# A change to a kernel

A Trainium2 kernel in raw Bass. Each change is traced through the code before it is run; then its result is given, and at the end why.

## The inputs

From the reference program:

~~~python
D_MODEL = 1024
BATCH = 1
SEQ = 256
DEPTH = 2
HEAD_DIM = 64
ATTN_SCALE = HEAD_DIM ** -0.5
ROPE_THETA = 10000.0
Q_BLOCK = 128
NEG_INF = -1e30
NORM_EPS = 1e-6
A_HEADS = D_MODEL // (4 * HEAD_DIM)
A_KV_HEADS = max(1, A_HEADS // 2)
A_WINDOW = 128
B_HEADS = D_MODEL // (4 * HEAD_DIM)
B_KV_HEADS = 1
CMP_STRIDE = 16
CMP_LEN = 2 * CMP_STRIDE
CMP_HIDDEN = 4 * HEAD_DIM
SLC_LEN = 64
SLC_TOPK = 16
NSA_WINDOW = 512
SLC_FORCED_SCORE = 1e9
C_HEAD_DIM = 128
C_HEADS = D_MODEL // (2 * C_HEAD_DIM)
CONV_WIDTH = 4
GDN_CHUNK = 64
D_FF_RAW = -(-8 * D_MODEL // 3)
D_FF = -(-D_FF_RAW // 256) * 256
A_Q = A_HEADS * HEAD_DIM
A_KV = A_KV_HEADS * HEAD_DIM
B_Q = B_HEADS * HEAD_DIM
B_KV = B_KV_HEADS * HEAD_DIM
B_GATES = 3 * B_HEADS
C_QK = C_HEADS * C_HEAD_DIM
MIX_WIDTH = A_Q + B_Q + C_QK
IN_SPLITS = (A_Q, A_KV, A_KV, B_Q, B_KV, B_KV, B_KV, B_KV, B_KV, B_KV, B_GATES, 3 * C_QK, C_QK, C_HEADS, C_HEADS)
IN_WIDTH = sum(IN_SPLITS)
N_HEADS = 16
A_HEADS_2 = 8
def setup_inputs(seed=0):
    out = dict(first_inputs(seed))
    for name, value in second_inputs(seed + 1).items():
        if name != "x":
            out[name + "_2"] = value
    return out
def setup_inputs(seed=0):
    import zlib
    import numpy as np
    out = dict(_drawn_inputs(seed))
    spreads = {}
    factors = {'attn_sinks': 5.828,
     'cmp_pe_k': 8.0,
     'cmp_pe_v': 3.861,
     'idx_k_norm_2': 3.211,
     'ffn_norm_2': 2.752,
     'conv_b_2': 2.769,
     'final_norm_2': 2.835}
    for name, (base, spread) in spreads.items():
        noise = np.random.default_rng([zlib.crc32(name.encode()), seed]).standard_normal(out[name].shape)
        drawn = base * np.exp(spread * noise) if base else spread * noise
        out[name] = jnp.asarray(drawn.astype(out[name].dtype))
    for name, factor in factors.items():
        out[name] = (out[name] * factor).astype(out[name].dtype)
    return out
~~~

## The kernel

This version passes the check below. Parts that the changes do not touch are left out, as marked.

~~~python
import concourse.bass as bass
from concourse import mybir
from contextlib import ExitStack
F32 = mybir.dt.float32
F32R = mybir.dt.float32r
ALU = mybir.AluOpType
ACT = mybir.ActivationFunctionType
AX = mybir.AxisListType
P = 128
S = 256
QT = S // P
D = 1024
KT = D // P
# ... lines 14 to 18 left out
CH = 512
HALF = KT * CH // 2
# ... lines 21 to 23 left out
ADA_FIRST = 2 * D // CH
SLOTS = 3
# ... lines 26 to 49 left out
CNW = 2782
# ... lines 51 to 53 left out
        self.eng, self.sem, self.n = eng, sem, 0
# ... lines 55 to 62 left out
def hybrid_then_mixture(nc, xT, c, vec1, vec2, consts, dist, table, ada, w_mix, w_tok, w_cmp, w_out, w_gu, w_dn,
# ... lines 64 to 66 left out
    halves = []
    count = dict(chunk=0, event=0, tile=0)
# ... lines 69 to 122 left out
    def halves_before(m):
        return 6 * (m // ADA_L) + m % ADA_L - ADA_FIRST
# ... lines 125 to 136 left out
    with ctx:
        def sb(name, shape):
            return ctx.enter_context(nc.sbuf_tensor(name, shape, F32))
        def sem(name):
            return ctx.enter_context(nc.semaphore(name))
        first_byte = (nc.sbuf_base + 31) // 32 * 32
        ring = sb("ring", [P, SLOTS, KT * CH])
# ... lines 144 to 147 left out
        sizes = dict(ring=4 * SLOTS * KT * CH, h=4 * KT * S, mix=4 * KT * S, lg=4 * DEPTH * NG * S)
# ... lines 149 to 151 left out
        cn = sb("cn", [P, CNW])
# ... lines 153 to 177 left out
        w_lo = split_part("w_lo", "ring", 0, SLOTS, KT * CH)
# ... lines 179 to 181 left out
        w_hi = split_part("w_hi", "arena", 6656, AHEAD, HALF)
# ... lines 183 to 214 left out
        cmp_part = view(5632, CH)
# ... lines 216 to 232 left out
        acc = view(18432, 2, CH)
        ada_late = view(19008, KT, CH)
# ... lines 235 to 244 left out
        bank = ctx.enter_context(nc.psum_tensor("bank", [P, 8, 512], F32))
# ... lines 246 to 255 left out
        def const(name):
            at, n = CN[name]
            return cn[:, at:at + n]
        ident = const("ident")
        upper = const("upper")
        def over(ap, n):
            return ap.rearrange("p (a m) -> p a m", a=1).to_broadcast([ap.shape[0], n, ap.shape[1]])
        def along(ap, n):
            return ap.rearrange("p (m a) -> p m a", a=1).to_broadcast([ap.shape[0], ap.shape[1], n])
# ... lines 265 to 270 stand in the diff
        slot_in = [sem(f"slot_in{s}") for s in range(SLOTS)]
        gemm_ready = sem("gemm_ready")
        gemm_freed = sem("gemm_freed")
        c_ready = sem("c_ready")
        late_sq = sem("late_sq")
        late_added = sem("late_added")
# ... lines 277 to 295 left out
        w_hi_ready = sem("w_hi_ready")
        w_lo_ready = sem("w_lo_ready")
# ... lines 298 to 368 left out
        def stage(name, us, logits_at=None):
            stages[name] = (len(units), len(units) + len(us))
            for i, U in enumerate(us):
# ... lines 372 to 375 left out
        LO, HI = slice(0, HD), slice(HD, P)
        def hybrid_units(l):
            us = []
            for qt in range(QT):
                qs, w = slice(qt * P, qt * P + P), P * (qt + 1)
                rows = [(0, LO), (1, LO), (0, HI), (1, HI)]
                us.append(dict(
                    q=[rot[r, t, qs] for t, r in rows], k=[rot[r, 2, 0:w] for _, r in rows], w=w,
                    bias=over(const("causal0") if qt == 0 else const("band1"), NG), sink=vec(l, "sink"),
# ... lines 385 to 390 left out
            for qt in range(QT):
                qs, w = slice(qt * P, qt * P + P), P * (qt + 1)
                causal = over(const("causal0") if qt == 0 else const("causal1"), NG)
                cm = const("cmp_mask")[:, qt * N_CMP:(qt + 1) * N_CMP]
                cval = const("cmp_valid")[:, qt * N_CMP:(qt + 1) * N_CMP]
# ... lines 396 to 411 left out
        def biased_units(q0, k0, v0, groups, bset, g0, sel, step=2):
            us = []
            for g in range(groups):
                for qt in range(QT):
                    qs, w = slice(qt * P, qt * P + P), P * (qt + 1)
# ... lines 417 to 444 left out
        def _(sp):
            sp.dma_start(c_in[:, :], c).then_inc(c_loaded, 16)
            def load(n, src, size):
# ... lines 448 to 450 left out
                sp.dma_start(ring[:, n % SLOTS, 0:size], src).then_inc(slot_in[n % SLOTS], 16)
            def load_phase(name, src, per_chunk, size):
# ... lines 453 to 455 left out
                for j in range(min(SLOTS, chunks)):
                    load(n0 + j, src[j], size)
                if turns > 1:
                    with sp.Fori(0, turns) as i:
                        for j in range(SLOTS):
                            sp.wait_ge(gemm_ready, i * (SLOTS * per_chunk) + e0 + per_chunk * (j + 1))
                            sp.dma_start(ring[:, (n0 + j) % SLOTS, 0:size].rearrange("p (a n) -> p a n", a=1),
                                         src[bass.ds(i * SLOTS + SLOTS + j, 1)].rearrange("a p n -> p a n"))\
                                .then_inc(slot_in[(n0 + j) % SLOTS], 16)
                    done = SLOTS * (turns + 1)
                else:
                    done = min(SLOTS, chunks)
                for j in range(done, chunks):
                    load(n0 + j, src[j], size)
            full = KT * CH
            def load_ada(m):
                load(ada_at[m], ada[m], full)
            for l in range(L1):
                if l == 0:
                    for dst, src in ((dist_sb[:, :, :], dist), (table_sb[:, :], table)):
                        sp.dma_start(dst, src).then_inc(tables_in, 16)
                    load_ada(0)
                    load_ada(1)
                    for dst, src in ((x[:, :, :], xT), (cn[:, 0:CN_FIRST], consts[:, 0:CN_FIRST]),
                                     (v1[:, :, 0:V1_FIRST], vec1[:, :, 0:V1_FIRST])):
                        sp.dma_start(dst, src).then_inc(first_in, 16)
                    for m in range(2, ADA_FIRST):
                        load_ada(m)
                m = ADA_L * l + ADA_FIRST
                for j, at in enumerate(phases[f"conv{l}"]["at"]):
                    if l == j == 0:
                        kind, value = chunk_end[at - SLOTS]
                        sp.wait_ge(acc_ready, value)
                        sp.dma_start(ring[:, at % SLOTS, 0:HALF], w_mix[0][0][:, 0:HALF]).then_inc(half_in_first, 16)
                        sp.dma_start(ring[:, at % SLOTS, HALF:2 * HALF], w_mix[0][0][:, HALF:2 * HALF])\
# ... lines 491 to 493 left out
                    if l == 0 and j == 1:
                        for dst, src in ((cn[:, CN_FIRST:CNW], consts[:, CN_FIRST:CNW]),
                                         (v1[:, :, V1_FIRST:V1W], vec1[:, :, V1_FIRST:V1W])):
                            sp.dma_start(dst, src).then_inc(consts_in, 16)
                load(phases[f"tok{l}"]["n0"], w_tok[l], KT * TOKW)
                for j, at in enumerate(phases[f"in{l}"]["at"]):
# ... lines 500 to 531 left out
        def _(pe):
# ... lines 533 to 542 left out
            def split_half(u, cols):
                n, part, size, _ = halves[u]
                hi = w_hi[:, u % AHEAD, 0:size].rearrange("p (k n) -> p k n", n=cols)
                lo = w_lo[:, n % SLOTS, part * size:(part + 1) * size].rearrange("p (k n) -> p k n", n=cols)
                return hi, lo
            def half_in(u):
                pe.wait_ge(w_lo_ready, u + 1)
# ... lines 550 to 554 left out
            def channel_tile(out, w, col, src, k0=0, ks=KT):
                (wh, wl), (xh, xl) = w, src
                for k in range(ks):
                    last = three(out, (wh[:, k, col:col + P], wl[:, k, col:col + P]), (xh[:, k0 + k, :], xl[:, k0 + k, :]),
                                 k0 + k == 0, k0 + k == KT - 1)
                return last
            def normalised(first):
                def wait(k):
                    pe.wait_ge(h_ready, first + k + 1)
                return wait
# ... lines 565 to 570 stand in the diff
                        last = three(bank[:, m, 0:S], (wh[:, k, cs], wl[:, k, cs]), (xh[:, k, :], xl[:, k, :]),
                                     k == 0, k == KT - 1)
                        if k == KT - 1:
                            last.then_inc(gemm_ready, 1)
            def token_tile(out, w, lo, hi, src, qt, k0=0, ks=KT):
                (wh, wl), (xh, xl) = w, src
                qs = slice(qt * P, qt * P + P)
                for k in range(ks):
                    last = three(out, (xh[:, k0 + k, qs], xl[:, k0 + k, qs]), (wh[:, k, lo:hi], wl[:, k, lo:hi]),
                                 k0 + k == 0, k0 + k == KT - 1)
                return last
# ... lines 582 to 588 stand in the diff
                        first_tiles(w, src, ready)
                        continue
                    for m in range(2):
                        t = j + 2 * part + m
                        tile_free(name, t)
                        channel_tile(bank[:, (first_bank + t) % 4, 0:S], w, m * P, src).then_inc(gemm_ready, 1)
            def tokens_chunk(name, nn, j, first_bank=0, parts=(0, 1)):
                for part in parts:
                    u = phases[name]["u0"] + 2 * nn + part
                    half_in(u)
                    w = split_half(u, CH // 2)
                    for qt in range(QT):
                        if part == 0:
                            tile_free(name, j + qt)
                        last = token_tile(bank[:, (first_bank + j + qt) % 4, CH // 2 * part:CH // 2 * (part + 1)], w, 0, CH // 2,
# ... lines 604 to 606 left out
            def norm_sums(n):
                for k in range(KT):
# ... lines 609 to 612 left out
                            pe.wait_ge(sq_added, added.index(n) + 1)
                        else:
                            pe.wait_ge(sq_ready, sq_before[n] + k - 2)
                    elif k % 2 == 0:
                        pe.wait_ge(sq_ready, sq_before[n] + k // 2 + 1)
# ... lines 618 to 626 stand in the diff
                for k in range(KT):
                    rows = slice(32 * (k % 4), 32 * (k % 4) + 32)
                    last = nc.tensor.matmul(bank[rows, ada_bank(m), :], c_wide[:, k, :], w[:, k, :],
                                            start=k < 4, stop=k >= 4, tile_position=(0, 32 * (k % 4)))
                last.then_inc(rows_ready, 2)
            def half_dots(m, half):
# ... lines 633 to 637 left out
                w = ring[:, ada_at[m] % SLOTS, :].rearrange("p (k n) -> p k n", k=KT)
                for k in range(KT):
                    rows = slice(32 * (k % 4), 32 * (k % 4) + 32)
# ... lines 641 to 643 left out
            def modulations(m0, m1):
                for m in range(m0, m1):
                    pe.wait_ge(acc_ready, m + 1)
                    for t in range(4):
                        at = MOD_COL + 4 * m + t
                        if ada_at[m] is not None:
                            sums_m, ones = acc[:, m % 2, :], const("pick")[:, 0:1]
                        else:
                            sums_m, ones = late_sums[:, m % 2, :], const("ones")[:, 0:1]
                        last = nc.tensor.matmul(bank[:, 7, at:at + 1], sums_m[:, t * P:t * P + P], ones,
                                                start=True, stop=True)
                    last.then_inc(mod_ready, 1)
# ... lines 656 to 666 left out
                    last = nc.tensor.matmul(bank[:, U["bank"] + s // 2, (s % 2) * S:(s % 2) * S + U["w"]],
                                            U["q"][s], U["k"][s], start=True, stop=True)
# ... lines 669 to 694 left out
            def group(l, j, srcs):
# ... lines 696 to 699 left out
                for i, src in enumerate(srcs):
                    last = nc.tensor.transpose(bank[:, GROUP_BANKS[j], i * P:i * P + P], src, ident)
# ... lines 702 to 706 left out
            def rotate(l, t):
# ... lines 708 to 712 left out
                nc.tensor.matmul(bank[:, 4 + t % 2, 0:S], const("rot"), raw[:, t, :], start=True, stop=True)\
# ... lines 714 to 722 left out
            def input_columns(l, ready):
                conv_name, name, src = f"conv{l}", f"in{l}", (hi_T, h_lo)
                columns_chunk(conv_name, 0, 0, src, ready)
                columns_chunk(conv_name, 1, 4, src)
                columns_chunk(conv_name, 2, 8, src, parts=(0,))
# ... lines 728 to 730 left out
                columns_chunk(conv_name, 2, 8, src, parts=(1,))
                for qt in range(QT):
                    tile_free(f"tok{l}", qt)
                for part in range(2):
                    u = phases[f"tok{l}"]["u0"] + part
                    half_in(u)
                    for qt in range(QT):
                        last = token_tile(bank[:, qt, 0:TOKW], split_half(u, TOKW), 0, TOKW, src, qt,
# ... lines 739 to 742 left out
                columns_chunk(name, 0, 0, src, first_bank=2, parts=(0,))
                token_major(l, 2)
                columns_chunk(name, 0, 0, src, first_bank=2, parts=(1,))
                rotate(l, 0)
                rotate(l, 1)
                columns_chunk(name, 1, 4, src, first_bank=2, parts=(0,))
                rotate(l, 2)
                rotate(l, 3)
                columns_chunk(name, 1, 4, src, first_bank=2, parts=(1,))
# ... lines 752 to 756 left out
            def mixing(l):
                m = ADA_L * l + ADA_FIRST
                u0 = stages[f"hybrid{l}"][0]
                pe.wait_ge(xpe_ready, 2 * (l + 1))
                for kv in range(2):
                    nn = phases[f"cmp{l}"]["n0"] + kv
                    chunk_in(nn)
                    w = ring[:, nn % SLOTS, :].rearrange("p (k n) -> p k n", k=CMP_PAIRS)
                    for k in range(CMP_PAIRS):
                        rows = slice(32 * (k % 4), 32 * (k % 4) + 32)
# ... lines 767 to 776 left out
                for j, srcs in enumerate(lists):
# ... lines 778 to 799 left out
                for lv in range(LEVELS):
# ... lines 801 to 810 left out
                    if lv:
                        modulations(m + lv - 1, m + lv)
# ... lines 813 to 869 left out
            def out_half(l, half, k0, k1):
                ph = phases[f"out{l}"]
                half_in(ph["u0"] + half)
                wh, wl = split_half(ph["u0"] + half, CH // 2)
                for m in range(2):
                    cs = slice(m * P, m * P + P)
# ... lines 876 to 882 left out
            def up(name, first, m_next=None):
                ph = phases[name]
                u0, t0 = ph["u0"], ph["t0"]
                def one(j, split, free):
                    for part in range(2):
                        pe.wait_ge(w_lo_ready, split + part)
                        w = split_half(u0 + 2 * j + part, CH // 2)
# ... lines 890 to 902 left out
                if m_next:
                    turn(0, 2)
                    modulations(m_next - 1, m_next)
# ... lines 906 to 908 left out
                for j in range(SLOTS * turns, 11):
                    if m_next and j == SLOTS * turns:
                        modulations(m_next, m_next + 1)
                    one(j, u0 + 2 * j + 1, t0 + 4 * j - 3)
            def down(name, done):
                ph = phases[name]
                def part_sum(j, part):
                    u = ph["u0"] + 2 * j + part
                    half_in(u)
# ... lines 918 to 923 left out
                def next_modulation(j):
                    if name == "dn0" and j in NEXT_ADA:
# ... lines 926 to 928 left out
                        modulations(m, m + NEXT_ADA.count(j))
                pe.wait_ge(hidden_ready, done - 5)
# ... lines 931 to 933 left out
                pe.wait_ge(hidden_ready, done)
# ... lines 935 to 944 left out
                last = nc.tensor.matmul(bank[0:16, a, 0:BIAS_W], table_sb[:, :], dist_sb[:, a, :], start=True, stop=True)
            last.then_inc(tab_ready, 1)
            pe.wait_ge(c_ready, 1)
            ada_dots(0)
            ada_dots(1)
            pe.wait_ge(first_in, 16 * 3)
# ... lines 951 to 959 stand in the diff
                    pe.wait_ge(mod_read, 4)
                    norm_sums(n)
                    stream_on(4)
                pe.wait_ge(tab_copied, 2)
                m = ADA_L * l + ADA_FIRST
# ... lines 965 to 967 left out
                stream_on(4)
# ... lines 969 to 971 left out
            def woven_halves(t0, h0):
                def taken(tiles):
                    pe.wait_ge(gemm_freed, t0 + tiles)
                def columns_half(i, j):
                    half_in(h0 + i)
                    w = split_half(h0 + i, CH // 2)
# ... lines 978 to 980 left out
                def tokens_half(i, j):
                    part = i % 2
                    half_in(h0 + i)
                    w = split_half(h0 + i, CH // 2)
                    for qt in range(QT):
                        if part == 0:
                            taken(j + qt - 2)
                        last = token_tile(bank[:, WOVEN[(j + qt) % 3], CH // 2 * part:CH // 2 * (part + 1)], w, 0, CH // 2,
# ... lines 989 to 992 left out
            def out_part(l, half, k0, k1, tiles=(0, 1)):
                out = phases[f"o{l}"]
                half_in(out["u0"] + half)
                wh, wl = split_half(out["u0"] + half, CH // 2)
                for m in tiles:
# ... lines 998 to 1000 left out
                    cs = slice(m * P, m * P + P)
# ... lines 1002 to 1006 left out
            def sum_late_squares(l):
                w = (2 - l) * S
                for slot, added, squares in ((0, 5, 0), (3, 0, 7), (2, 0, 8)):
# ... lines 1010 to 1013 left out
                    last = nc.tensor.matmul(bank[:, 6, 0:w], const("ones"), late_squares[:, slot, 0:w],
                                            start=(slot == 0), stop=(slot == 2))
                last.then_inc(late_ssq, 1)
            def turn_rows(l):
                pe.wait_ge(row_ready, l + 1)
                for qt in range(QT):
                    last = nc.tensor.matmul(bank[:, 5, qt:qt + 1], rstd[0:1, qt * P:qt * P + P], const("ones")[0:1, 0:1],
# ... lines 1021 to 1033 left out
            def even_layer(first):
# ... lines 1035 to 1038 left out
                half_in(h0)
                first_tiles(split_half(h0, CH // 2), (hi_T, h_lo), normalised(first))
                sum_late_squares(0)
                columns_half(1, 2)
                for part in range(2):
                    half_in(h0 + 2 + part)
# ... lines 1045 to 1058 left out
                nc.tensor.matmul(bank[:, 6, 0:S], const("halves"), tmp[:, 0, :], start=True, stop=True)\
# ... lines 1060 to 1132 left out
            def odd_layer(first):
# ... lines 1134 to 1137 left out
                half_in(ph["u0"])
                first_tiles(split_half(ph["u0"], CH // 2), (hi_T, h_lo), normalised(first))
# ... lines 1140 to 1202 left out
            for l, woven_layer in enumerate((even_layer, odd_layer)):
                woven_layer(norm_end[n] - KT)
                norm_sums(n + 1)
                stream_on(4)
# ... lines 1207 to 1211 left out
        def _(act):
            ch = Chain(act, act_chain)
            def norm_squares(n):
                ph = phases[norm_input[n]] if norm_input[n] else None
                for j in range(4):
                    if ph:
# ... lines 1218 to 1221 left out
                        if j == 3 and n in added:
                            nc.scalar.activation(std[:, 0:1], const("eps"), ACT.Sqrt)
# ... lines 1224 to 1231 left out
                nc.scalar.activation(std[:, :], bank[:, 7, 0:S], ACT.Sqrt, bias=const("eps"), scale=1.0 / D)\
# ... lines 1233 to 1235 left out
            def norm_high(n, shift=None):
                for k in range(KT):
                    act.wait_ge(hn_ready, KT * split_norms.index(n) + k + 1)
                    if shift is None:
                        ins = nc.scalar.activation(hi_T[:, k, :], h[:, k, :], ACT.Copy)
                    else:
                        ins = nc.scalar.activation(hi_T[:, k, :], h[:, k, :], ACT.Identity, bias=shift[:, k:k + 1])
                    ins.then_inc(h_hi_ready, 1)
            def high(u, turn=None, late_now=False):
                if u >= len(halves) or (u in late and not late_now):
                    return
                n, part, size, _ = halves[u]
# ... lines 1248 to 1253 stand in the diff
                    used = halves[u - AHEAD][3]
                    act.wait_ge(gemm_ready, used if turn is None else turn * (4 * SLOTS) + used)
                nc.scalar.activation(w_hi[:, u % AHEAD, 0:size], ring[:, slot, part * size:(part + 1) * size], ACT.Copy)\
                    .then_inc(w_hi_ready, 1)
            def late_high(l, u0, u1):
                for u in range(u0, u1):
                    high(phases[f"out{l}"]["u0"] + u, late_now=True)
            def ada_rows(m):
# ... lines 1262 to 1264 left out
                nc.scalar.activation(acc[:, m % 2, :], bank[:, ada_bank(m), :], ACT.Copy).then_inc(acc_ready, 1)
            def ada_half(m, half):
# ... lines 1267 to 1269 left out
                nc.scalar.activation(acc[:, m % 2, half * S:half * S + S], bank[:, 7, 0:S], ACT.Copy)\
                    .then_inc(acc_ready if half else half_copied, 1)
            def take(name, j, dst, src, func=ACT.Copy):
                act.wait_ge(gemm_ready, phases[name]["tile_event"][j])
                nc.scalar.activation(dst, src, func).then_inc(gemm_freed, 1)
# ... lines 1275 to 1283 left out
            def copy_pt(u):
# ... lines 1285 to 1287 left out
                for kt, m in key_tiles(u):
                    last = nc.scalar.activation(pT[0:m, u % 2, kt, :], bank[0:m, 4 + kt, :], ACT.Copy)
                last.then_inc(pt_ready, 1)
            def take_conv(l, t):
                act.wait_ge(gemm_ready, phases[f"conv{l}"]["tile_event"][t])
                nc.scalar.activation(conv_in[:, t, 3:3 + S], bank[:, t % 4, 0:S], ACT.Copy)
                nc.scalar.activation(conv[:, t, :], bank[:, t % 4, 0:S], ACT.Copy,
# ... lines 1295 to 1297 left out
            def rows_of(l, part):
                for cc in range(2):
                    j, b = 2 * part + cc, 4 + cc
                    act.wait_ge(gt_ready, 15 * l + j + 1)
                    if part < 2:
# ... lines 1303 to 1306 left out
                        nc.scalar.activation(tok[:, part, GH * cc:GH * cc + GH, :], four(bank[:, b, :]), ACT.Copy)\
                            .then_inc(gt_copied, 1)
                    else:
                        for i in range(GH):
                            at = 160 + GH * cc + i
                            last = nc.scalar.activation(vb[:, GH * cc + i, :], bank[:, b, i * P:i * P + P], ACT.Copy,
                                                        scale=small[:, at:at + 1])
                        last.then_inc(gt_copied, 1)
            def input_columns(l):
# ... lines 1316 to 1351 left out
                nc.scalar.activation(small[:, 128:144], small[:, 128:144], ACT.Sqrt, bias=const("eps")).then_inc(g_fun, 1)
# ... lines 1353 to 1360 left out
            def mixing(l):
                m = ADA_L * l + ADA_FIRST
                u0 = stages[f"hybrid{l}"][0]
                def group(j, dst):
                    act.wait_ge(gt_ready, 15 * l + j + 1)
                    nc.scalar.activation(dst, four(bank[:, (j - 6) % 4, :]), ACT.Copy).then_inc(gt_copied, 1)
                act.wait_ge(gemm_ready, phases[f"cmp{l}"]["e0"] + 2)
                nc.scalar.activation(cmp_part, bank[:, 6, :], ACT.Copy).then_inc(cmp_rows, 1)
# ... lines 1369 to 1381 left out
                nc.scalar.activation(kcT[:, :], bank[:, 6, 0:N_CMP], ACT.Copy)
                nc.scalar.activation(vc[:, :], bank[0:N_CMP, 6, 64:64 + HD], ACT.Copy).then_inc(kc_ready, 1)
                for lv in range(LEVELS):
                    for half in range(2 if lv else 0):
                        act.wait_ge(t1_ready, l * 2 * LEVELS + 2 * lv + half + 1)
                        nc.scalar.activation(T1[:, 4 * half:4 * half + 4, :],
                                             four(bank[:, (2 if lv % 2 else 0) + half, :]), ACT.Copy).then_inc(t1_copied, 1)
# ... lines 1389 to 1397 left out
                for half in range(2):
                    nc.scalar.activation(U[:, 4 * half:4 * half + 4, :], four(bank[:, half, :]), ACT.Copy)
                nc.scalar.activation(wT, four(bank[:, 2, :]), ACT.Copy).then_inc(u_copied, 1)
                copy_pt(u0 + 7)
                act.wait_ge(state_ready, l + 1)
                nc.scalar.activation(st, four(bank[:, 3, :]), ACT.Copy).then_inc(state_copied, 1)
                late_high(l, 2, AHEAD)
                for cc in range(2):
# ... lines 1406 to 1412 left out
                    nc.scalar.activation(small[:, at], small[:, 144 + GH * cc:148 + GH * cc], ACT.Sqrt,
                                         bias=const("eps"), scale=1.0 / GD).then_inc(o_std, 1)
                    if cc == 0:
                        act.wait_ge(o_evac, evacs_before(stages[f"hybrid{l}"][1]))
                        nc.scalar.activation(hi_T[:, 0:4, :], mix[:, 0:4, :], ACT.Copy).then_inc(mix_hi_ready, 1)
# ... lines 1418 to 1425 left out
            def hidden_high(j):
                at = slice(2 * j, 2 * j + 2) if isinstance(j, int) else bass.ds(j * 2, 2)
                nc.scalar.activation(act_hi[:, at, :], act_T[:, at, :], ACT.Copy).then_inc(act_hi_ready, 1)
# ... lines 1429 to 1432 left out
            for a in range(2):
                nc.scalar.activation(tab_rows[:, a, :], bank[0:16, a, 0:BIAS_W], ACT.Copy).then_inc(tab_copied, 1)
# ... lines 1435 to 1477 left out
            def squares_and_high(l, n):
                u0 = phases[late_norms[l]]["u0"]
                for k in range(KT):
# ... lines 1481 to 1484 left out
                    nc.scalar.activation(hi_T[:, k, :], h[:, k, :], ACT.Copy).then_inc(h_hi_ready, 1)
# ... lines 1486 to 1501 left out
            def mix_high_woven(tiles, units_done):
                act.wait_ge(o_evac, evacs_before(units_done))
                nc.scalar.activation(mix_hi_woven[:, tiles, :], mix[:, tiles, :], ACT.Copy).then_inc(mix_hi_ready, 1)
# ... lines 1505 to 1508 left out
            def tokens_taken(name, j, at, first, half):
                for qt in range(QT):
                    act.wait_ge(gemm_ready, phases[name]["tile_event"][j + qt])
                    nc.scalar.activation(vv2[:, qt, CH * half:CH * half + CH], bank[:, WOVEN[(first + j + qt) % 3], :],
                                         ACT.Copy, scale=r_column[:, qt:qt + 1]).then_inc(gemm_freed, 1)
# ... lines 1514 to 1523 left out
            def even_layer():
# ... lines 1525 to 1539 left out
                nc.scalar.activation(std[:, :], bank[:, 6, 0:S], ACT.Sqrt, bias=const("eps"), scale=1.0 / HD)\
# ... lines 1541 to 1571 left out
                mix_high_woven(slice(0, 4), u0 + 4)
# ... lines 1573 to 1577 left out
                mix_high_woven(slice(4, 6), u0 + 6)
# ... lines 1579 to 1582 left out
                mix_high_woven(slice(6, KT), u0 + 8)
            def odd_layer():
# ... lines 1585 to 1611 left out
                mix_high_woven(slice(0, 4), u0 + 4)
# ... lines 1613 to 1617 left out
                mix_high_woven(slice(4, 6), u0 + 6)
                copy_pt(u0 + 7)
                mix_high_woven(slice(6, KT), u0 + 8)
            n += 1
            act.wait_ge(vec2_in, 16)
            for l, woven_layer in enumerate((even_layer, odd_layer)):
# ... lines 1624 to 1630 left out
                def value_chunk(j, turn=None):
# ... lines 1632 to 1637 left out
                    for b in range(2):
                        act.wait_ge(gemm_ready, step + ph["e0"] + 4 * j + 2 * b + 2)
                        act.wait_ge(act_ready, products)
                        for half in range(2):
                            at = 4 * j + 2 * b + half if turn is None else turn * (4 * SLOTS) + 4 * j + 2 * b + half
                            at = slice(at, at + 1) if turn is None else bass.ds(at, 1)
# ... lines 1644 to 1659 left out
        def _(dve):
# ... lines 1661 to 1668 left out
            def normalise_into(n, scale, out, sig):
                rms(n)
                for k in range(KT):
                    normalise_tile(k, scale, out, sig)
            def normalise(n, scale, shift=None):
                if n:
# ... lines 1675 to 1681 stand in the diff
                    else:
                        ins = V.scalar_tensor_tensor(out=h_lo[:, k, :], in0=h[:, k, :], scalar=shift[:, k:k + 1],
                                                     in1=hi_T[:, k, :].bitcast(F32), op0=ALU.add, op1=ALU.subtract)
                    ins.then_inc(h_ready, 1)
                    if k + NORM_AHEAD < KT:
                        normalise_tile(k + NORM_AHEAD, scale, h, hn_ready)
                if norm_input[n]:
                    low(phases[norm_input[n]]["u1"] - 1 + AHEAD)
            def low(u, turn=None, late_now=False):
                if u >= len(halves) or (u in late and not late_now):
                    return
                n, part, size, _ = halves[u]
                at = slice(part * size, (part + 1) * size)
# ... lines 1695 to 1700 stand in the diff
                    .then_inc(mix_ready, 1)
            def mix_low_woven(done, tiles):
                dve.wait_ge(mix_hi_ready, done)
                V.tensor_tensor(mix_lo[:, tiles, :], mix[:, tiles, :], mix_hi_woven[:, tiles, :].bitcast(F32), ALU.subtract)\
                    .then_inc(mix_ready, 1)
            def hidden_low(j, done):
                dve.wait_ge(act_hi_ready, done)
                at = slice(2 * j, 2 * j + 2) if isinstance(j, int) else bass.ds(j * 2, 2)
                V.tensor_tensor(act_lo[:, at, :], act_T[:, at, :], act_hi[:, at, :].bitcast(F32), ALU.subtract)\
# ... lines 1710 to 1777 left out
            def decays(l):
                dve.wait_ge(gc_ready, l + 1)
                ch(V.tensor_copy(gc, bank[:, 7, 0:NCH]))
                for i in range(NCH):
                    ch.mark(V.tensor_scalar(Dm[:, i, :], bank[:, 4 + i // 4, (i % 4) * P:(i % 4) * P + P],
                                            gc[:, i:i + 1], 0.0, ALU.subtract, ALU.min))
                for cc in range(2):
                    last = V.tensor_tensor(
                        ekd[:, 4 * cc:4 * cc + 4],
                        bank[:, 4 + cc, :].rearrange("p (a n) -> p a n", a=4)[:, :, P - 1], gc[:, 4 * cc:4 * cc + 4],
                        ALU.subtract)
# ... lines 1789 to 1798 left out
            def rope(l, t):
                dve.wait_ge(gemm_freed, phases[f"in{l}"]["t0"] + t + 1)
                dve.wait_ge(rot_ready, 6 * l + t + 1)
                ch.mark(V.tensor_tensor(tmp[:, 0, :], raw[:, t, :], const("cos"), ALU.mult))
                ch(V.tensor_tensor(tmp[:, 1, :], bank[:, 4 + t % 2, 0:S], const("sin"), ALU.mult))
                V.tensor_tensor(rot[:, t, :], tmp[:, 0, :], tmp[:, 1, :], ALU.add).then_inc(rope_done, 1)
                dve.wait_ge(rope_done, 7 * l + t + 1)
            def blocks(l):
                ch(V.memset(xpe[:, :, :, :], 0.0))
                dve.wait_ge(gemm_freed, phases[f"in{l}"]["t0"] + 8)
                for kv, pe_name in enumerate(("pe_k", "pe_v")):
                    for two, rows in enumerate((LO, HI)):
# ... lines 1811 to 1830 left out
            def input_columns(l):
                u0 = phases[f"conv{l}"]["u0"]
                def lows(i0, i1):
                    for i in range(i0, i1):
                        low(u0 + i)
# ... lines 1836 to 1864 left out
            def mixing(l):
# ... lines 1866 to 1875 left out
                V.tensor_tensor(MbT[:, 0], MT, over(const("levels")[:, 0:P], NCH), ALU.mult).then_inc(mb_ready, 1)
                recip(u0)
                logits(u0 + 1)
                for lv in range(LEVELS):
                    there = 0 if lv % 2 else 2
                    for half in range(2):
                        hs = slice(4 * half, 4 * half + 4)
                        if lv == 0:
# ... lines 1884 to 1887 left out
                            V.tensor_tensor(XT[:, hs], over(ident, 4), MbT[:, 0, hs], ALU.subtract).then_inc(x_upd, 1)
                        else:
# ... lines 1890 to 1892 left out
                            if lv < LEVELS - 1:
                                ps = bank[:, there, :].rearrange("p (a n) -> p a n", a=4)
                                V.tensor_tensor(X[:, hs], X[:, hs], ps, ALU.subtract)
                            ps = bank[:, there + 1, :].rearrange("p (a n) -> p a n", a=4)
                            V.tensor_tensor(XT[:, hs], XT[:, hs], ps, ALU.subtract).then_inc(x_upd, 1)
# ... lines 1898 to 1901 left out
                    if lv >= 5:
                        low(phases[f"out{l}"]["u0"] + lv - 5, late_now=True)
# ... lines 1904 to 1906 left out
                V.tensor_tensor(U[:, GH:NCH], U[:, GH:NCH], bank[:, 0, :].rearrange("p (a n) -> p a n", a=4), ALU.subtract)\
                    .then_inc(vnew_ready, 1)
                dve.wait_ge(z_scaled, l + 1)
                for cc in range(2):
                    dve.wait_ge(o_std, 2 * l + cc + 1)
                    at = slice(152 + GH * cc, 156 + GH * cc)
# ... lines 1913 to 1919 left out
                    if cc == 0:
                        mix_low(3 * l + 1, slice(0, 4), slice(0, S))
                for cc in range(2):
                    cs = slice(cc * P, cc * P + P)
                    dve.wait_ge(mix_hi_ready, 3 * l + cc + 2)
                    V.tensor_tensor(mix_lo[:, 4:8, cs], bank[:, (3, 1)[cc], :].rearrange("p (a n) -> p a n", a=4),
                                    hi_T[:, 4:8, cs].bitcast(F32), ALU.subtract).then_inc(mix_ready, 1)
                low(phases[f"out{l}"]["u0"] + 2, late_now=True)
            def postponed(k, gain):
                V.tensor_scalar(h[:, k, :], x[:, k, :], gain[:, k:k + 1], None, ALU.mult).then_inc(hn_ready, 1)
            def postponed_low(n, k):
                dve.wait_ge(h_hi_ready, KT * split_norms.index(n) + k + 1)
                V.tensor_tensor(h_lo[:, k, :], h[:, k, :], hi_T[:, k, :].bitcast(F32), ALU.subtract).then_inc(h_ready, 1)
# ... lines 1933 to 1953 left out
            def late_norm(l):
# ... lines 1955 to 1963 left out
                low(phases["first"]["u0"] + AHEAD)
                for k in range(KT):
                    ch.mark(V.scalar_tensor_tensor(out=x[:, k, :], in0=x[:, k, :], scalar=const("final1")[:, k:k + 1],
# ... lines 1967 to 1971 left out
            def residual(name, gate, late=None):
                ph = phases[name]
                each = 2 if ph["kinds"][0] == "down" else 1
                if each == 2:
                    low(ph["u0"] + AHEAD)
                for k in range(KT):
                    if name == "dn0" and k == KT - 1:
                        dve.wait_ge(mod_ready, ADA_L + ADA_FIRST)
                        modulation(1, 0, ADA_FIRST)
# ... lines 1981 to 1999 left out
                    for u in used:
                        if u < ph["u1"] - 1 and not (each == 2 and u == ph["u0"]):
                            low(u + AHEAD)
# ... lines 2003 to 2011 left out
            def highest(qt, r0, r1):
                w = P * (qt + 1)
                mask = const("causal0") if qt == 0 else const("causal1")
# ... lines 2015 to 2036 left out
            dve.wait_ge(c_ready, 1)
            rms(0)
            n = 0
            for l in range(L1):
                if l:
# ... lines 2042 to 2048 stand in the diff
                    dve.wait_ge(mod_read, 1)
                normalise(n, gain[:, l, 0, :], mod[:, l, 0:8])
                m = ADA_L * l + ADA_FIRST
                input_columns(l)
                mixing(l)
                dve.wait_ge(mod_ready, m + 6)
                modulation(l, ADA_FIRST, ADA_L - 2)
                ch(norm_gain(l, 1))
                dve.wait_ge(w_lo_ready, phases[f"out{l}"]["u0"] + AHEAD)
# ... lines 2058 to 2060 left out
                def gate_chunk(j, turn=None):
                    step = 0 if turn is None else turn * (4 * SLOTS)
                    tiles = 0 if turn is None else turn * (2 * SLOTS)
                    for b in range(2):
# ... lines 2065 to 2067 left out
                        at = slice(at, at + 1) if turn is None else bass.ds(at, 1)
# ... lines 2069 to 2071 left out
                        low(ph["u0"] + 2 * j + b + AHEAD, turn)
# ... lines 2073 to 2082 left out
                if l == L1 - 1:
                    dve.wait_ge(vec2_in, 16)
                    ch(V.tensor_tensor(both_gains, const("final1"), vec_b(0, "norm_attn"), ALU.mult))
                residual(f"dn{l}", mod[:, l, 40:48], (0, n + 3, both_gains) if l == L1 - 1 else None)
                n += 2
            def index_sums(i):
                g, qt, w = i // QT, i % QT, P * (i % QT + 1)
                dve.wait_ge(ix_relu, i + 1)
                for s in range(NG):
                    col = wi[:, qt, NG * g + s:NG * g + s + 1]
                    src = rel[:, i % 2, s, 0:w]
                    if g == 0 and s == 0:
                        ins = V.tensor_scalar(score[:, qt, 0:w], src, col, None, ALU.mult)
                    else:
                        ins = V.scalar_tensor_tensor(out=score[:, qt, 0:w], in0=src, scalar=col,
# ... lines 2098 to 2103 left out
            def even_layer():
# ... lines 2105 to 2107 left out
                for i in range(1, 4):
                    low(h0 + i + AHEAD)
                dve.wait_ge(gemm_freed, phases["even"]["t0"])
                V.tensor_tensor(qk2[:, 24, :], qk2[:, 24, :], rstd[:, :], ALU.mult).then_inc(k_scaled, 1)
                low(h0 + 4 + AHEAD)
# ... lines 2113 to 2115 left out
                V.scalar_tensor_tensor(out=qk2[:, 24, :], in0=qk2[:, 24, :], scalar=const("knorm"), in1=r_first,
                                       op0=ALU.mult, op1=ALU.mult).then_inc(ki_ready, 1)
                low(h0 + 5 + AHEAD)
                low(h0 + 6 + AHEAD)
                index_sums(0)
                index_sums(1)
                low(h0 + 7 + AHEAD)
                index_sums(2)
                index_sums(3)
                low(h0 + 8 + AHEAD)
# ... lines 2126 to 2128 left out
                low(h0 + 9 + AHEAD)
# ... lines 2130 to 2134 left out
                low(h0 + 10 + AHEAD)
                recip(u0)
                highest(0, 4, 8)
                low(h0 + 11 + AHEAD)
# ... lines 2139 to 2142 left out
                low(h0 + 12 + AHEAD)
# ... lines 2144 to 2147 left out
                low(h0 + 13 + AHEAD)
# ... lines 2149 to 2153 left out
                low(h0 + 14 + AHEAD)
# ... lines 2155 to 2158 left out
                low(h0 + 15 + AHEAD)
# ... lines 2160 to 2162 left out
                mix_low_woven(mixed + 1, slice(0, 4))
                low(h0 + 16 + AHEAD)
                evac(u0 + 4)
                scale_keys(14, "even", 24)
                low(h0 + 17 + AHEAD)
# ... lines 2168 to 2170 left out
                mix_low_woven(mixed + 2, slice(4, 6))
# ... lines 2172 to 2175 left out
                mix_low_woven(mixed + 3, slice(6, KT))
            def odd_layer():
# ... lines 2178 to 2180 left out
                low(h0 + AHEAD)
                late_norm(1)
                scale_keys(2, "odd", 4)
                low(h0 + 1 + AHEAD)
                low(h0 + 2 + AHEAD)
                late_columns(1)
                logits(u0)
                low(h0 + 3 + AHEAD)
                logits(u0 + 1)
                recip(u0)
                low(h0 + 4 + AHEAD)
                recip(u0 + 1)
                low(h0 + 5 + AHEAD)
                evac(u0)
                scale_keys(6, "odd", 10)
                low(h0 + 6 + AHEAD)
# ... lines 2197 to 2455 left out
~~~

## The check

Each version is built for the chip and then run in the instruction-level simulator with its race detector on. The run must end, and the outputs must be finite and agree with the reference within bounds. A version can fail by a data race, a semaphore race, a deadlock, NaN or inf, wrong values, a read of memory that it has not written, or a refusal by the build. The simulator fills memory that was never written with NaN and refuses most reads of bytes that still belong to an earlier tile. The race detector takes semaphore waits and drains, with what follows from them, as order. Queue order serves between TensorE's matmuls and transposes, except in the row-tile case below; on another engine it does not order a compute instruction's write after an earlier compute instruction's read, whatever the distance. It also counts as data races, when nothing orders them, two engines on one PSUM bank and 32-partition quadrant, reads included; two matmuls from different row tiles of one tiling mode into one bank and quadrant; and two Pool instructions in which different Q7 cores both read or both write the same 16 partitions, the cores being counted from each operand's start partition. A wait on an engine's compute instruction covers its earlier compute instructions. Most reads of SBUF or PSUM bytes last written under another tensor's name are refused, padding included.

## Change 1, to the kernel above

~~~diff
--- before.py
+++ after.py
@@ -265,6 +265,8 @@
         first_in = sem("first_in")
         consts_in = sem("consts_in")
         half_in_first = sem("half_in_first")
+        first_hi_ready = sem("first_hi_ready")
+        first_lo_ready = sem("first_lo_ready")
         tables_in = sem("tables_in")
         vec2_in = sem("vec2_in")
         c_loaded = sem("c_loaded")
@@ -565,6 +567,8 @@
             def first_tiles(w, src, ready):
                 (wh, wl), (xh, xl) = w, src
                 for k in range(KT):
+                    if k == KT // 2:
+                        half_in(0)
                     ready(k)
                     for m in range(2):
                         cs = slice(m * P, m * P + P)
@@ -582,7 +586,10 @@
             def columns_chunk(name, nn, j, src, ready=None, first_bank=0, parts=(0, 1)):
                 for part in parts:
                     u = phases[name]["u0"] + 2 * nn + part
-                    half_in(u)
+                    if u == 0:
+                        pe.wait_ge(first_lo_ready, 1)
+                    else:
+                        half_in(u)
                     w = split_half(u, CH // 2)
                     if ready and j + part == 0:
                         tile_free(name, 0)
@@ -618,9 +625,9 @@
                     last = nc.tensor.matmul(bank[:, 7, 0:S], const("ones"), h[:, k, :],
                                             start=(k == 0), stop=(k == KT - 1))
                 last.then_inc(ssq_ready, 1)
-            def stream_on(count):
+            def stream_on(count, src=cn[:, 0:CH]):
                 for _ in range(count):
-                    nc.tensor.matmul(bank[:, 6, :], const("ones"), cn[:, 0:CH], start=True, stop=True)
+                    nc.tensor.matmul(bank[:, 6, :], const("ones"), src, start=True, stop=True)
             def ada_dots(m):
                 chunk_in(ada_at[m])
                 w = ring[:, ada_at[m] % SLOTS, :].rearrange("p (k n) -> p k n", k=KT)
@@ -951,9 +958,11 @@
             norm_sums(0)
             ada_dots(2)
             pe.wait_ge(std_ready, 1)
-            modulations(0, ADA_FIRST - 1)
+            modulations(0, ADA_FIRST - 2)
+            stream_on(3, x[:, 0:2, :])
             ada_dots(ADA_FIRST - 1)
-            modulations(ADA_FIRST - 1, ADA_FIRST)
+            modulations(ADA_FIRST - 2, ADA_FIRST)
+            stream_on(4, x[:, 0:2, :])
             n = 0
             for l in range(L1):
                 if l:
@@ -1248,6 +1257,10 @@
                 slot, arrived = n % SLOTS, 16 * (n // SLOTS + 1)
                 if u == 0:
                     act.wait_ge(half_in_first, 16)
+                    for part, done in enumerate((first_hi_ready, w_hi_ready)):
+                        at = slice(part * HALF // 2, (part + 1) * HALF // 2)
+                        nc.scalar.activation(w_hi[:, 0, at], ring[:, slot, at], ACT.Copy).then_inc(done, 1)
+                    return
                 elif part == 0 or u == 1:
                     act.wait_ge(slot_in[slot], arrived if turn is None else turn * 16 + arrived)
                 if u >= AHEAD:
@@ -1675,7 +1688,11 @@
                     rms(n)
                 for k in range(NORM_AHEAD):
                     normalise_tile(k, scale, h, hn_ready)
+                if n == 0:
+                    first_low(0)
                 for k in range(KT):
+                    if n == 0 and k == 2:
+                        first_low(1)
                     dve.wait_ge(h_hi_ready, KT * split_norms.index(n) + k + 1)
                     if shift is None:
                         ins = V.tensor_tensor(h_lo[:, k, :], h[:, k, :], hi_T[:, k, :].bitcast(F32), ALU.subtract)
@@ -1695,6 +1712,12 @@
                 dve.wait_ge(w_hi_ready, u + 1 if turn is None else turn * (2 * SLOTS) + u + 1)
                 V.tensor_tensor(w_lo[:, n % SLOTS, at], ring[:, n % SLOTS, at], w_hi[:, u % AHEAD, 0:size].bitcast(F32),
                                 ALU.subtract).then_inc(w_lo_ready, 1)
+            def first_low(part):
+                at = slice(part * HALF // 2, (part + 1) * HALF // 2)
+                dve.wait_ge((first_hi_ready, w_hi_ready)[part], 1)
+                slot = halves[0][0] % SLOTS
+                V.tensor_tensor(w_lo[:, slot, at], ring[:, slot, at], w_hi[:, 0, at].bitcast(F32), ALU.subtract)\
+                    .then_inc((first_lo_ready, w_lo_ready)[part], 1)
             def mix_low(done, tiles, cs):
                 dve.wait_ge(mix_hi_ready, done)
                 V.tensor_tensor(mix_lo[:, tiles, cs], mix[:, tiles, cs], hi_T[:, tiles, cs].bitcast(F32), ALU.subtract)\
@@ -2042,7 +2065,6 @@
                     ch(V.memset(conv_in[:, :, 0:3], 0.0))
                 if l == 0:
                     dve.wait_ge(first_in, 16 * 3)
-                    low(0)
                     dve.wait_ge(mod_ready, ADA_FIRST)
                     modulation(0, 0, ADA_FIRST)
                     norm_gain(0, 0).then_inc(mod_read, 1)
~~~

### Trace

1. The hunks, in order.
- Two semaphores are added: `first_hi_ready` and `first_lo_ready`.
- `first_tiles` gains `half_in(0)` at `k == KT // 2`, that is k = 4.
- `columns_chunk` waits `first_lo_ready >= 1` for u = 0, in place of `half_in(0)`.
- `stream_on` takes a source, by default `cn[:, 0:CH]`. It still writes bank 6.
- The PE prologue (`ADA_FIRST` = 2·1024/512 = 4) becomes modulations 0–1, three matmuls over `x[:, 0:2, :]`, `ada_dots(3)`, modulations 2–3, then four more over x.
- ACT `high(0)` becomes two copies into `w_hi[:, 0, ...]`. They increment `first_hi_ready`, then `w_hi_ready`.
- DVE `normalise` calls `first_low(0)` before its k loop and `first_low(1)` at k = 2, for n = 0.
- `first_low` subtracts a quarter chunk into `w_lo`, incrementing `first_lo_ready` or `w_lo_ready`.
- `low(0)` is removed ahead of the `mod_ready` wait.

2. Ranges of the split. HALF = 8·512/2 = 2048. `slice(part * HALF // 2, (part + 1) * HALF // 2)` gives 0:1024 and 1024:2048. `split_half` views the half as `(k n)` with n = 256, so k = 0–3 lie in 0:1024 and k = 4–7 in 1024:2048. The wait at k = 4 falls exactly at the seam. Half 0 has part 0, so the `w_lo` offset is 0 on both sides, and the slot comes from `halves[0][0] % SLOTS` on both sides. `u % AHEAD` is 0, which matches `w_hi[:, 0, at]`.

3. Are bytes read before they are written? ACT waits `half_in_first` at 16, which the DMA of `ring[:, at % SLOTS, 0:HALF]` increments, so both quarters have landed. DVE `first_low(0)` waits `first_hi_ready` ≥ 1, set by the ACT copy of 0:1024. `first_low(1)` waits `w_hi_ready` ≥ 1, set by the second copy. PE waits `first_lo_ready` before k = 0 and `w_lo_ready` ≥ 1 before k = 4. Each chain carries DMA, ACT, DVE and PE in order, so hi and lo are both present.

4. `w_lo` is laid over "ring". Can the DVE write of a quarter destroy ring bytes ACT still has to read? `first_low(0)` writes 0:1024 only after ACT's copy of 0:1024 has incremented. ACT may at that time read 1024:2048, which is disjoint. `first_low(1)` writes the rest after `w_hi_ready`. The DMA for the other half goes to HALF:2·HALF. The names and in-place form are those of `V.tensor_tensor(w_lo[:, n % SLOTS, at], ring...` in `low`, so each byte is read under the name that last wrote it.

5. Counts. `w_hi_ready` still gets one increment for u = 0, since the first quarter goes to its own semaphore and `return` skips the old copy. `w_lo_ready` gets one, from `first_low(1)`. `low(1)` comes in `input_columns`, after `normalise`, provided `norm_input[0]` is empty as the test in `norm_squares` allows; that list is not printed. DVE alone makes these increments, in u order, so `half_in(u)` at u + 1 keeps its meaning. The later `first_tiles` calls in the woven layers meet `half_in(0)` already satisfied. The two new semaphores are each incremented and waited at 1.

6. Is there a cycle between ACT and DVE? DVE sends `hn_ready` for `NORM_AHEAD` tiles, then blocks in `first_low(0)` until ACT has run `high(0)`. If ACT placed `high(0)` after its norm copies, which need all eight `hn_ready`, both would stop. The removed code answers this: `low(0)` waited `w_hi_ready` ≥ 1 before any `hn_ready` was sent, so in the passing program ACT reaches `high(0)` ahead of `norm_high(0)`. ACT's queue order is not altered. At k = 2, `first_low(1)` needs only ACT's next copy, so it cannot block on PE.

7. Waits lost with `low(0)`. DVE's wait on `w_hi_ready` used to precede `modulation(0, 0, ADA_FIRST)`. What remains is `first_in` at 48 and `mod_ready` at 4. The latter comes from PE matmuls that follow `norm_sums(0)`, so overwriting h in `normalise_tile` is still ordered after the last PE read of the squares. ACT's bank 7 read for std is ordered by PE's `std_ready` wait before any modulation. The first-use reads of `w_hi` and `w_lo` have their own waits from step 3.

8. Reuse after the delayed subtraction. `high(AHEAD)` overwrites `w_hi[:, 0]` after `gemm_ready` reaches the event of half 0. Those increments come at k = 7, after PE waited `w_lo_ready` ≥ 1, hence after both DVE reads. Ring refills hang on the same gemm events. The later DVE read is therefore covered.

9. PE prologue values. `modulations(0, 2)` waits `acc_ready` 1 and 2. `ada_dots(3)` now follows `acc_ready` ≥ 2 rather than ≥ 3. `acc[:, m % 2, :]` for m = 3 replaces m = 1, which modulation 1 has read by `mod_ready` 2; for m = 2 it replaces m = 0. ACT's guard is in lines 1262–1264, left out. A guard of `mod_ready` ≥ m − 1 is all the two buffers need, and PE supplies 2 before modulation 2. Then `acc_ready` 3 and 4 follow, and `mod_ready` ends at 4 as DVE expects.

10. Could `ada_dots(3)` overwrite a bank that ACT is still reading? `ada_bank` is not printed. Rotation over two or three banks puts m = 3 on the bank of m = 1 or m = 0, both emptied at `acc_ready` 2. Only sharing with m = 2 would race. Likewise the first three streams write bank 6 while ACT may still be copying m = 2, so bank 6 must not be `ada_bank(2)`. No printed line shows either conflict. The second group of streams follows `acc_ready` ≥ 4 and is free of this question.

11. The new source x. PE waited `first_in` at 48, which covers x and `cn[:, 0:CN_FIRST]`; `const("ones")` was already read by `norm_sums(0)`. Using x avoids cn columns that may arrive only with `consts_in`. `x[:, 0:2, :]` is 2·256 = 512 fp32 columns and `bank[:, 6, :]` is 512, one PSUM bank, as the Trainium skill on PSUM requires. The moving pattern has two free dims against one in the output, with equal counts and contiguous; whether the builder compares dims is not printed. The first DVE write of x is in the residual, after PE's far later projection results, and a wait on those covers the earlier x reads.

12. Bank 6 overlap in the streams: the banks printed for this phase are 7 for sums and modulations, 0 and 1 for the table, and 0–3 for the first tiles. PE-to-PE order serves between full-row matmuls. `start=True, stop=True` leaves no accumulation open, and no consumer reads the dummy output.

13. Weighing. The riskiest new access is PE reading the first quarter of `w_lo` before the half is complete; `pe.wait_ge(first_lo_ready, 1)` together with `half_in(0)` at k = 4 closes it. The ACT/DVE cycle is closed by the old position of `low(0)`. What remains is the unseen `ada_bank` map and the shape of the x operand, neither of which shows a fault. The forecast is a pass.

Verdict before the run: it passes the check (chance of passing: 80 in 100).

### Result

The version passed the check.

## Why change 1 passed

A near version read memory that it had not written, or went out of bounds:

~~~text
RuntimeError: Attempt to read data for sbuf tensor cn (id: 14) accessed memory that's partially uninitialized
~~~

From that version to this one:

~~~diff
--- before.py
+++ after.py
@@ -626,7 +626,7 @@
                                             start=(k == 0), stop=(k == KT - 1))
                 last.then_inc(ssq_ready, 1)
-            def stream_on(count):
+            def stream_on(count, src=cn[:, 0:CH]):
                 for _ in range(count):
-                    nc.tensor.matmul(bank[:, 6, :], const("ones"), cn[:, 0:CH], start=True, stop=True)
+                    nc.tensor.matmul(bank[:, 6, :], const("ones"), src, start=True, stop=True)
             def ada_dots(m):
                 chunk_in(ada_at[m])
@@ -960,8 +960,8 @@
             pe.wait_ge(std_ready, 1)
             modulations(0, ADA_FIRST - 2)
-            stream_on(3)
+            stream_on(3, x[:, 0:2, :])
             ada_dots(ADA_FIRST - 1)
             modulations(ADA_FIRST - 2, ADA_FIRST)
-            stream_on(4)
+            stream_on(4, x[:, 0:2, :])
             n = 0
             for l in range(L1):
@@ -1716,5 +1716,6 @@
                 at = slice(part * HALF // 2, (part + 1) * HALF // 2)
                 dve.wait_ge((first_hi_ready, w_hi_ready)[part], 1)
-                V.tensor_tensor(w_lo[:, 0, at], ring[:, 0, at], w_hi[:, 0, at].bitcast(F32), ALU.subtract)\
+                slot = halves[0][0] % SLOTS
+                V.tensor_tensor(w_lo[:, slot, at], ring[:, slot, at], w_hi[:, 0, at].bitcast(F32), ALU.subtract)\
                     .then_inc((first_lo_ready, w_lo_ready)[part], 1)
             def mix_low(done, tiles, cs):
~~~

The easiest place to break was the source of the new filler matmuls. By then PE has waited `pe.wait_ge(first_in, 16 * 3)`. The three DMAs behind it bring all of x, `cn[:, 0:CN_FIRST]` and part of v1. The rest, `cn[:, CN_FIRST:CNW]`, is issued only at `l == 0 and j == 1` under `consts_in`.

`stream_on(3, x[:, 0:2, :])` reads 2·256 = 512 columns that the wait covers, and fills the 512 columns of `bank[:, 6, :]`. The near version called `stream_on(3)` and `stream_on(4)` there, so each matmul read `cn[:, 0:CH]`, also 512 columns. Its message names cn as "partially uninitialized". `CN_FIRST` is not printed, but the message implies that it is below 512, so those reads ran past the landed columns. The older `stream_on` calls keep the cn default; the printed ones stand later in the program.

The rule comes from the check: unwritten memory may not be read by a plain matmul like these, even when the result in bank 6 is discarded.

The split itself holds through `pe.wait_ge(first_lo_ready, 1)` before k = 0 and `half_in(0)` at k = 4, where 4·256 = 1024 meets the seam of the two copies. The diff also replaces slot 0 in `first_low` by `halves[0][0] % SLOTS`, the slot that `high` reads; the message, which names cn, does not report on that line.

The trace in hindsight. Step 11 decided it: it tied x to `first_in` at 48 and noted that cn columns may arrive only with `consts_in`, which is the near version's fault. Steps 2 and 3 recount correctly: 0:1024 and 1024:2048, k = 0–3 and 4–7.

Steps 9 and 10 rested on left-out lines, the ACT guard on acc and the `ada_bank` map; the two- or three-bank rotation was a guess. Step 5 rested on the unprinted `norm_input[0]`. The pass settles, for the simulator, that the three early streams into bank 6 race with no ACT read. It also settles that the builder takes `x[:, 0:2, :]` against a flat bank. Neither is settled for a chip (not run).

To carry over. When filler matmuls are moved earlier in a prologue, check that every column of their source is covered by a DMA already waited for, even if the result is never read; a tensor loaded in two parts is the case to look for.
